# A change to a kernel

A Trainium2 kernel in raw Bass. Each change is traced through the code before it is run; then its result is given, and at the end why.

## The inputs

From the reference program:

~~~python
D_MODEL = 1024
BATCH = 1
SEQ = 1024
DEPTH = 1
DEC_BATCH = 8
DEC_SEQ = 4
PAST_LEN = 4096
PAGE_SIZE = 128
HEAD_DIM = 64
N_HEADS_A = 8
N_KV_A = 4
GQA_GROUP = N_HEADS_A // N_KV_A
N_HEADS_B = 8
DILATED_BRANCHES = ((128, 1), (512, 4), (2048, 16))
MAX_WINDOW = 2048
Q_BLOCK = 128
D_FF = 2816
CONV_W = 3
PLE_DIM = 256
RMS_EPS = 1e-6
NEG_INF = -1e30
ATTN_SCALE = HEAD_DIM ** -0.5
WIDTH_A_Q = N_HEADS_A * HEAD_DIM
WIDTH_A_KV = N_KV_A * HEAD_DIM
WIDTH_B = N_HEADS_B * HEAD_DIM
D_MIX = WIDTH_A_Q + WIDTH_B
D_IN = WIDTH_A_Q + 2 * WIDTH_A_KV + N_HEADS_A + 3 * WIDTH_B
SPLIT_POINTS = (WIDTH_A_Q,
                WIDTH_A_Q + WIDTH_A_KV,
                WIDTH_A_Q + 2 * WIDTH_A_KV,
                WIDTH_A_Q + 2 * WIDTH_A_KV + N_HEADS_A,
                WIDTH_A_Q + 2 * WIDTH_A_KV + N_HEADS_A + WIDTH_B,
                WIDTH_A_Q + 2 * WIDTH_A_KV + N_HEADS_A + 2 * WIDTH_B)
kernel_name = 'hymba_fox_dilated_convffn_step'
def setup_inputs(seed: int = 0) -> dict:
    key = jax.random.key(seed)
    ks = iter(jax.random.split(key, 40))
    nrm = lambda shape, scale: scale * jax.random.normal(next(ks), shape, jnp.float32)
    gain = lambda: 1.0 + nrm((DEPTH, D_MODEL), 0.1)
    n_pages = PAST_LEN // PAGE_SIZE
    n_pool = (DEC_BATCH * n_pages * 5) // 4
    win_len = min(MAX_WINDOW, PAST_LEN)
    perm = jax.random.permutation(next(ks), n_pool)
    page_table = perm[:DEC_BATCH * n_pages].reshape(DEC_BATCH, n_pages).astype(jnp.int32)
    return {
        'x_prompt': nrm((BATCH, SEQ, D_MODEL), 1.0),
        'x_sample': nrm((DEC_BATCH, DEC_SEQ, D_MODEL), 1.0),
        'p_prompt': nrm((DEPTH, BATCH, SEQ, PLE_DIM), 1.0),
        'p_sample': nrm((DEPTH, DEC_BATCH, DEC_SEQ, PLE_DIM), 1.0),
        'cache_fox_k': nrm((DEPTH, n_pool, PAGE_SIZE, N_KV_A, HEAD_DIM), 1.0),
        'cache_fox_v': nrm((DEPTH, n_pool, PAGE_SIZE, N_KV_A, HEAD_DIM), 1.0),
        'cache_fox_logf': jax.nn.log_sigmoid(2.5 + nrm((DEPTH, n_pool, PAGE_SIZE, N_HEADS_A), 1.0)),
        'cache_win_k': nrm((DEPTH, DEC_BATCH, win_len, N_HEADS_B, HEAD_DIM), 1.0),
        'cache_win_v': nrm((DEPTH, DEC_BATCH, win_len, N_HEADS_B, HEAD_DIM), 1.0),
        'state_conv': nrm((DEPTH, DEC_BATCH, CONV_W - 1, 2 * D_FF), 1.0),
        'page_table': page_table,
        'g_attn_pre': gain(),
        'w_in': nrm((DEPTH, D_MODEL, D_IN), D_MODEL ** -0.5),
        'b_forget': jax.random.uniform(next(ks), (DEPTH, N_HEADS_A), jnp.float32, 1.0, 4.0),
        'w_out': nrm((DEPTH, D_MIX, D_MODEL), D_MIX ** -0.5),
        'g_attn_post': gain(),
        'g_ffn_pre': gain(),
        'w_up': nrm((DEPTH, D_MODEL, 2 * D_FF), D_MODEL ** -0.5),
        'conv_w': nrm((DEPTH, CONV_W, 2 * D_FF), CONV_W ** -0.5),
        'conv_b': nrm((DEPTH, 2 * D_FF), 0.01),
        'w_down': nrm((DEPTH, D_FF, D_MODEL), D_FF ** -0.5),
        'g_ffn_post': gain(),
        'g_ple': gain(),
        'w_ple_gate': nrm((DEPTH, D_MODEL, D_MODEL), D_MODEL ** -0.5),
        'w_ple': nrm((DEPTH, PLE_DIM, D_MODEL), PLE_DIM ** -0.5),
    }
def setup_inputs(seed=0):
    import zlib
    import numpy as np
    out = dict(_drawn_inputs(seed))
    spreads = {}
    factors = {'conv_b': 7.087, 'g_ple': 4.817}
    for name, (base, spread) in spreads.items():
        noise = np.random.default_rng([zlib.crc32(name.encode()), seed]).standard_normal(out[name].shape)
        drawn = base * np.exp(spread * noise) if base else spread * noise
        out[name] = __import__('jax').numpy.asarray(drawn.astype(out[name].dtype))
    for name, factor in factors.items():
        out[name] = (out[name] * factor).astype(out[name].dtype)
    return out
~~~

## The kernel

This version passes the check below. Parts that the changes do not touch are left out, as marked.

~~~python
import numpy as np
import concourse.bass as bass
from concourse import mybir
from contextlib import ExitStack
F32 = mybir.dt.float32
F32R = mybir.dt.float32r
BF16 = mybir.dt.bfloat16
I32 = mybir.dt.int32
ALU = mybir.AluOpType
ACT = mybir.ActivationFunctionType
AX = mybir.AxisListType
ds = bass.ds
D_MODEL = 1024
SEQ = 1024
DEC_BATCH = 8
DEC_SEQ = 4
PAST_LEN = 4096
PAGE = 128
HEAD = 64
HEADS_A = 8
KV_A = 4
GROUP_A = HEADS_A // KV_A
HEADS_B = 8
WINDOW = 2048
D_FF = 2816
PLE = 256
EPS = 1e-6
SCALE = HEAD ** -0.5
NEG = -1e30
N_PAGES = PAST_LEN // PAGE
GROUPS = DEC_BATCH * N_PAGES // PAGE
P = 128
N_NEW = DEC_BATCH * DEC_SEQ
# ... lines 34 to 37 left out
NPT = SEQ // P
CH = 512
# ... lines 40 to 43 left out
DENSE_ROWS = 4
WIN_ROWS = DENSE_ROWS + (WINDOW - DENSE_ROWS * P) // (P * 16 // DEC_SEQ)
HALF = 2 * P
# ... lines 47 to 49 left out
def norm_and_project(nc, d, sh):
    with ExitStack() as ctx:
        sb = lambda n, s, t=F32: ctx.enter_context(nc.sbuf_tensor(n, s, t))
        pb = lambda n, s, t=F32: ctx.enter_context(nc.psum_tensor(n, s, t))
        sem = lambda n: nc.alloc_semaphore(n)
# ... lines 55 to 130 left out
        with nc.Block() as block:
            @block.sync
            def _(sp):
# ... lines 134 to 153 left out
                for c in range(NC):
                    for t in range(NT):
# ... lines 156 to 158 left out
                        for c0, cols, rows in destinations(c, t):
                            sp.dma_start(rows, z_out[:TILES[t][1], t % 3, c0:c0 + cols]).then_inc(stored[t % 3], 16)
# ... lines 161 to 165 left out
                sp.dma_start(d["fl_s"], sh["logf"][:N_NEW, NPT, :]).then_inc(lf_stored, 16)
# ... lines 167 to 170 left out
            def _(pool):
                nc.gpsimd.memset(sh["ident"][:, :], 0.0).then_inc(ident_ready, 1)
                pool.wait_ge(ident_ready, 1)
                nc.gpsimd.affine_select(out=sh["ident"][:, :], in_=sh["ident"][:, :], compare_op=ALU.not_equal,
                                        fill=1.0, base=0, pattern=[[-1, P]], channel_multiplier=1)\
                    .then_inc(ident_ready, 1)
            @block.scalar
            def _(act):
# ... lines 179 to 202 left out
                def log_forget():
# ... lines 204 to 208 left out
                    nc.scalar.activation(lf_tmp[:, :, :], lf_tmp[:, :, :], ACT.Ln, bias=1.0).then_inc(lf_act, 1)
# ... lines 210 to 229 left out
            def _(dve):
# ... lines 231 to 236 left out
                def norm_tile(t):
                    n = TILES[t][1]
                    dve.wait_ge(squared, t + 1)
                    nc.vector.tensor_scalar(rms[:n, t:t + 1], mean_sq[:n, t:t + 1], 1.0 / D_MODEL, EPS,
                                            ALU.mult, ALU.add).then_inc(mean_ready, 1)
# ... lines 242 to 248 left out
                    nc.vector.scalar_tensor_tensor(out=x_norm[:n, t % 2, :], in0=x_in[:n, t % 2, :],
                                                   scalar=rstd[:n, t:t + 1], in1=gain[:n, :],
                                                   op0=ALU.mult, op1=ALU.mult).then_inc(normed, 1)
# ... lines 252 to 336 left out
def build_tables(nc, d, sh):
# ... lines 338 to 348 stand in the diff
        p_within = ctx.enter_context(nc.psum_tensor("t_p_within", [P, HEADS_A, NPT], F32))
# ... lines 350 to 365 stand in the diff
                                        fill=0.0, base=0, pattern=[[1, P]], channel_multiplier=-1).then_inc(pool_step, 1)
                nc.gpsimd.affine_select(out=sh["mask_bf"][:, :], in_=sh["mask_bf"][:, :], compare_op=ALU.is_ge,
# ... lines 368 to 374 stand in the diff
            @block.vector
            def _(dve):
                steps = [0]
                def chained(ins):
# ... lines 379 to 399 stand in the diff
                chained(nc.vector.memset(carry[:, :, :], 1.0))
                chained(nc.vector.memset(carry[:, :, 0:1], 0.0))
                dve.wait_ge(sums_ready, 1)
                chained(nc.vector.tensor_copy(totals[:, :, :], p_totals[:, :, :]))
                flat = lambda a: a[:, :, :].rearrange("p h t -> p (h t)")
# ... lines 405 to 414 stand in the diff
    PAIRS = 4
    UNITS = 2 * NPT
    ALL = PAIRS * UNITS
    ORDER = QB_ORDER
    COPIES = 2 // NK
    TILE0 = 0 if kind == "A" else CH // P
    col0 = 0 if kind == "A" else CH
    with ExitStack() as ctx:
        n_ = kind.lower() + "_"
        sb = lambda n, s, t=F32: ctx.enter_context(nc.sbuf_tensor(n_ + n, s, t))
        pb = lambda n, s, t=F32: ctx.enter_context(nc.psum_tensor(n_ + n, s, t))
        sem = lambda n: nc.alloc_semaphore(n_ + n)
# ... lines 427 to 442 left out
        p_scores = pb("p_scores", [P, 2, SEQ])
# ... lines 444 to 452 left out
        normed = sem("normed")
# ... lines 454 to 459 stand in the diff
            stack_events += [("bias", h, half) for h in range(2) for half in range(2)]
        NS = len(stack_events)
        def unit(u):
            i, v = divmod(u, UNITS)
# ... lines 464 to 469 left out
        for u in range(ALL):
# ... lines 471 to 488 left out
        def evacuate(eng, e, copy):
            eng.wait_ge(turned, e + 1)
            if len(events[e]) == 3:
# ... lines 492 to 495 left out
                ins = copy(probs_t[:, block % 2, b0:b0 + nb, h, :],
                           p_turn[:, e % 2, 0:nb * P].rearrange("p (b q) -> p b q", q=P))
            else:
                i, what, h, half = events[e]
                to = {"q": q_t, "kh": kh_t, "kl": kl_t, "bias": bias}[what]
                ins = copy(to[:, i % 2, h, half * CH:(half + 1) * CH], p_turn[:, e % 2, :])
            ins.then_inc(turn_act if e % 2 == 0 else turn_dve, 1)
        with nc.Block() as block:
            @block.sync
            def _(sp):
                kv = ("fk_p", "fv_p") if kind == "A" else ("wk_p", "wv_p")
                for i in range(PAIRS):
                    if i >= 1:
                        sp.wait_ge(high_ready, 2 * i)
                        sp.wait_ge(low_ready, 2 * i)
                    sp.dma_start(q_raw[:, :, :, :].rearrange("p t h e -> p t (h e)"),
                                 d["q_scratch"][0:SEQ, col0 + i * P:col0 + (i + 1) * P]
                                 .rearrange("(t p) e -> p t e", p=P)).then_inc(q_loaded, 16)
                    sp.dma_start(k_raw[:, :, :, :].rearrange("p t h e -> p t (h e)"),
                                 d[kv[0]][:, i * KW:(i + 1) * KW].rearrange("(t p) e -> p t e", p=P))\
                        .then_inc(k_loaded, 16)
                    if i >= 1:
                        sp.wait_ge(v_loaded, 16 * COPIES * i)
                    if i >= 2:
                        sp.wait_ge(weighed, NPT * (i - 1))
                    for c in range(COPIES):
# ... lines 522 to 530 stand in the diff
                                       .rearrange("b (j o) -> (b j) o", o=1)).then_inc(ids_loaded, 16)
                    pool.wait_ge(ids_loaded, 16 * GROUPS)
                    for g in range(GROUPS):
                        nc.gpsimd.indirect_dma_start(
                            out=sh["pages"][:, g, :], out_offset=None,
# ... lines 536 to 541 stand in the diff
                    act.wait_ge(q_loaded, 16 * (i + 1))
                    if i >= 1:
# ... lines 544 to 546 left out
                def split_k(i):
                    act.wait_ge(k_loaded, 16 * (i + 1))
                    for t in range(2):
                        ins = nc.scalar.activation(k_high[:, :, :, t, :].bitcast(F32R), k_raw[:, :, :, :], ACT.Copy)
                    ins.then_inc(high_ready, 1)
# ... lines 552 to 557 left out
                def read_out(n):
                    i, _, qb, _ = unit(2 * n)
                    act.wait_ge(weighed, n + 1)
                    for h in range(2):
                        part = slice(h * HEAD, (h + 1) * HEAD)
                        ins = nc.scalar.activation(sh["rows_t"][part, TILE0 + i, qb * P:(qb + 1) * P],
                                                   p_out[part, n % 2, h * P:(h + 1) * P], ACT.Copy)
                    ins.then_inc(out_read, 1)
# ... lines 566 to 568 left out
                    evacuate(act, e, nc.scalar.copy)
                for u in range(ALL + 2):
# ... lines 571 to 576 stand in the diff
                            split_k(i + 1)
                    if u >= 2:
# ... lines 579 to 583 left out
                for n in range((ALL + 1 - 5) // 2 + 1, ALL // 2):
                    read_out(n)
            @block.vector
            def _(dve):
# ... lines 588 to 592 left out
                def split_k(i):
                    dve.wait_ge(high_ready, 2 * i + 2)
                    for t in range(2):
                        ins = nc.vector.tensor_tensor(k_low[:, :, :, t, :].bitcast(F32R), k_raw[:, :, :, :],
                                                      k_high[:, :, :, t, :], ALU.subtract)
                    ins.then_inc(low_ready, 1)
                def make_bias(i, h):
                    if kind == "A":
                        ins = nc.vector.tensor_tensor(
                            diag[:, h], sh["ident"][:, None, :].broadcast_to([P, NPT, P]),
                            sh["neg_c"][:, 2 * i + h, :][:, :, None].broadcast_to([P, NPT, P]), ALU.mult)
                    else:
                        ins = nc.vector.scalar_tensor_tensor(
# ... lines 606 to 608 left out
                    ins.then_inc(diag_ready, 1)
# ... lines 610 to 623 left out
                def normalise(u):
# ... lines 625 to 628 left out
                    nc.vector.tensor_scalar(probs[:, u % 4, 0:n], probs[:, u % 4, 0:n], recip[:, u % 4:u % 4 + 1],
                                            None, ALU.mult).then_inc(normed, 1)
# ... lines 631 to 636 left out
                for u in range(ALL + 2):
                    i, v = divmod(u, UNITS)
                    if u < ALL:
# ... lines 640 to 645 stand in the diff
                        if v == 2:
                            split_k(i + 1)
                        if v in (4, 6):
                            if v == 4 and kind == "A":
# ... lines 650 to 656 left out
            def _(pe):
                def stack(e):
# ... lines 659 to 668 left out
                    src = {"q": q_parts, "kh": k_high, "kl": k_low}[what]
# ... lines 670 to 674 left out
                def score(u):
# ... lines 676 to 681 left out
                    for c0 in range(0, n, CH):
                        c1 = min(n, c0 + CH)
                        masked = kind == "A" and c1 == n
# ... lines 685 to 734 left out
def sample_tables(nc, d, sh):
    SEQS = DEC_BATCH // GROUPS
    RUNS = GROUPS * HEADS_A * SEQS
    with ExitStack() as ctx:
        sb = lambda n, s, t=F32: ctx.enter_context(nc.sbuf_tensor("c_" + n, s, t))
        pb = lambda n, s, t=F32: ctx.enter_context(nc.psum_tensor("c_" + n, s, t))
        sem = lambda n: nc.alloc_semaphore("c_" + n)
        pages, pages_loaded = sh["pages"], sh["pages_loaded"]
        by_pos = sb("by_pos", [P, GROUPS, HEADS_A, P])
        totals = sb("totals", [P, RUNS, N_PAGES])
        sums = sb("sums", [P, RUNS, N_PAGES])
        carry = sb("carry", [P, RUNS, N_PAGES])
        same = sb("same", [N_NEW, N_NEW])
        own = sb("own", [N_NEW, DEC_BATCH])
# ... lines 749 to 802 stand in the diff
                    pe.wait_ge(pages_loaded[g], 16)
                    for h in range(HEADS_A):
                        e = g * HEADS_A + h
                        last = nc.tensor.transpose(p_big[:, e * P:(e + 1) * P], pages[:, g, h::HEADS_A],
                                                   sh["ident"][:, :])
                last.then_inc(pe_step, 1)
                pe.wait_ge(act_step, 1)
                for m, out in ((sh["ones"], p_sum), (sh["tri"], p_big)):
                    for j in range(4):
                        last = nc.tensor.matmul(out[:, j * CH:(j + 1) * CH], m[:, :],
                                                by_pos[:, :, :, :].rearrange("p g h n -> p (g h n)")[:, j * CH:(j + 1) * CH],
# ... lines 814 to 820 stand in the diff
            def _(act):
# ... lines 822 to 829 stand in the diff
                def chained(ins):
                    steps[0] += 1
                    ins.then_inc(dve_step, 1)
                    dve.wait_ge(dve_step, steps[0])
# ... lines 834 to 838 left out
                flat = lambda a: a[:, :, :].rearrange("p r n -> p (r n)")
                chained(nc.vector.tensor_tensor_scan(flat(sums), flat(carry), flat(totals), 0.0, ALU.mult, ALU.add))
                chained(nc.vector.tensor_tensor(totals[:, :, :], totals[:, :, :], sums[:, :, :], ALU.subtract))
                dve.wait_ge(pe_step, 3)
                view = "p (g h b) n -> p g h b n"
                tot_v = totals[:, :, :].rearrange(view, g=GROUPS, h=HEADS_A)
                sum_v = sums[:, :, :].rearrange(view, g=GROUPS, h=HEADS_A)
                in_v = p_big[:, :].rearrange("p (g h b n) -> p g h b n", g=GROUPS, h=HEADS_A, n=N_PAGES)
                for g in range(GROUPS):
                    for b in range(SEQS):
                        last = nc.vector.tensor_tensor(
# ... lines 850 to 856 stand in the diff
                        own[:, None, g * SEQS:(g + 1) * SEQS].broadcast_to([N_NEW, HEADS_A, SEQS]), ALU.mult)
                chained(last)
                chained(nc.vector.tensor_reduce(past_sum[:, :], past[:, :, :], AX.X, ALU.add))
# ... lines 860 to 895 stand in the diff
    ROWS = N_PAGES // 2 if A else WIN_ROWS
    KEYSETS = N_PAGES if A else WIN_ROWS
    PAIRS = KV_A // 2 if A else HEADS_B // 2
    G = GROUP_A if A else 1
    QC = 2 * G * DEC_SEQ
    QN = PAIRS * QC
    KW = PAIRS * P
    HALVES = KW // HALF
    col0 = 0 if A else CH
    TURNS = DEC_BATCH // 2
    with ExitStack() as ctx:
        n_ = "d" + kind.lower() + "_"
        sb = lambda n, s, t=F32: ctx.enter_context(nc.sbuf_tensor(n_ + n, s, t))
        pb = lambda n, s, t=F32: ctx.enter_context(nc.psum_tensor(n_ + n, s, t))
        sem = lambda n: nc.alloc_semaphore(n_ + n)
# ... lines 911 to 953 left out
        def load_pages(eng, i, b, cache):
            keys = cache == "cache_fox_k"
            for r0 in range(0, ROWS, BATCH):
                n = b * ROWS + r0
                if keys:
                    eng.wait_ge(turned, 2 * ROWS * i + n + BATCH)
                    eng.sem_inc(spare, 1)
                elif r0 == 0:
                    eng.wait_ge(weighed, 2 * i + b + 1)
                    eng.sem_inc(spare, 1)
# ... lines 964 to 966 left out
                for e in range(2 * BATCH):
# ... lines 968 to 970 left out
                    src = d[cache][0].rearrange("n s h e -> n s (h e)")[ds(ids[e], 1)].rearrange("o s e -> (o s) e")
                    eng.dma_start(dst, src).then_inc(done, 16)
        def load_window(eng, i, b, cache):
# ... lines 974 to 978 left out
            eng.sem_inc(spare, 1)
            src = d[cache][0].rearrange("b s h e -> b s (h e)")[ds(2 * i + b, 1)].rearrange("o s e -> (o s) e")
            for c in range(ROWS):
                if c < DENSE_ROWS:
                    r0 = WINDOW - (DENSE_ROWS - c) * P
                    rows = src[r0:r0 + P, :]
                else:
                    r0 = (c - DENSE_ROWS) * CH
# ... lines 987 to 996 left out
        with nc.Block() as block:
            @block.sync
            def _(sp):
                if A:
                    sp.dma_start(table[:, :], d["page_table"].rearrange("(o b) j -> o (b j)", o=1)).then_inc(table_loaded, 16)
                sp.dma_start(q_in[:, :], d["q_scratch"][SEQ:TOK, col0:col0 + CH]).then_inc(setup_loaded, 16)
                sp.dma_start(k_new[:, :], d["fk_s" if A else "wk_s"]).then_inc(setup_loaded, 16)
# ... lines 1004 to 1014 left out
                sp.wait_ge(out_ready, 2 + DEC_BATCH)
                for h in range(QN // DEC_SEQ):
                    f, c0 = divmod(h // G * HEAD, HALF)
                    sp.dma_start(d["mix_scratch"][SEQ:TOK, col0 + h * HEAD:col0 + (h + 1) * HEAD]
                                 .rearrange("(b t) e -> t b e", t=DEC_SEQ),
                                 out_all[h * DEC_SEQ:(h + 1) * DEC_SEQ, :, f, c0:c0 + HEAD]).then_inc(stored, 16)
                sp.wait_ge(stored, 16 * (QN // DEC_SEQ))
            @block.gpsimd
            def _(pool):
                nc.gpsimd.memset(v_in[:, :, :, :, HALF:], 1.0)
                nc.gpsimd.memset(v_new[:, :, HALF:], 1.0).then_inc(ones_ready, 1)
                if A:
                    pool.wait_ge(table_loaded, 16)
                with pool.Fori(0, TURNS) as i:
                    def spread(ready, src, dst, op, done, b):
                        pool.wait_ge(ready, 2 * i + b + 1)
                        pool.sem_inc(spare, 1)
                        nc.gpsimd.partition_all_reduce(dst[:, b], src[:, b], P, op).then_inc(done, 1)
                    if A:
                        load_pages(pool, i, 0, "cache_fox_v")
                    spread(maxed, part_max, all_max, RMAX, max_spread, 0)
                    if A:
                        load_pages(pool, i, 1, "cache_fox_v")
                    spread(maxed, part_max, all_max, RMAX, max_spread, 1)
            @block.tensor
            def _(pe):
                pe.sem_inc(turned, K_RING)
                pe.sem_inc(scored, 2)
                pe.sem_inc(weighed, 2)
# ... lines 1044 to 1098 left out
            def _(act):
                act.sem_inc(turn_act, 1)
                with act.Fori(0, TURNS) as i:
                    def evacuate(n):
                        act.wait_ge(turned, K_RING + 2 * ROWS * i + n + 1)
                        nc.scalar.copy(k_t[:, n % 2, :], p_turn[:, n % 2, :]).then_inc(turn_act, 1)
                    def exp(b):
                        act.wait_ge(shifted, 2 * i + b + 1)
                        act.wait_ge(weighed, 2 * i + b + 1)
                        nc.scalar.activation(probs[:, b], logits[:, b], ACT.Exp).then_inc(exped, 1)
                    for n in range(2 * ROWS):
                        if n == ROWS + ROWS // 2 + 1:
                            exp(0)
                        if n % 2 == 0:
                            evacuate(n)
                    exp(1)
# ... lines 1115 to 1188 left out
PIECE = TOK // 3
# ... lines 1190 to 1200 left out
        sb = lambda n, s, t=F32: ctx.enter_context(nc.sbuf_tensor("o_" + n, s, t))
        pb = lambda n, s, t=F32: ctx.enter_context(nc.psum_tensor("o_" + n, s, t))
        sem = lambda n: nc.alloc_semaphore("o_" + n)
# ... lines 1204 to 1269 left out
            def _(pool):
                nc.gpsimd.memset(sum_sq[:, :, :], 0.0).then_inc(added, 1)
                for n in range(NP * KT):
                    q = n % NP
                    pool.wait_ge(squared, n + 1)
                    pool.wait_ge(added, n + 1)
                    nc.gpsimd.tensor_tensor(sum_sq[:, q, :], sum_sq[:, q, :], square[:, n % 2, :], ALU.add)\
                        .then_inc(added, 1)
                pool.wait_ge(turn_read, NT + 1)
                pool.wait_ge(rstd_ready, 1)
                add_scaled(pool, nc.gpsimd, PIECES[0], scaled_pool, 0)
# ... lines 1281 to 1364 left out
            def _(dve):
                nc.vector.memset(sh["eps"][:, :], EPS).then_inc(eps_ready, 1)
                def split_w(m):
                    dve.wait_ge(w_hi_ready, m + 1)
                    nc.vector.tensor_tensor(w_lo[:, m % SLOTS], w_raw[:, m % SLOTS], w_hi[:, m % SLOTS].bitcast(F32),
                                            ALU.subtract).then_inc(w_lo_ready, 1)
                split_w(0)
                for k in range(KT):
                    dve.wait_ge(mix_hi_ready, k + 1)
                    nc.vector.tensor_tensor(mix_lo[:, k, :], sh["rows_t"][:, k, :], mix_hi[:, k, :].bitcast(F32),
                                            ALU.subtract).then_inc(mix_lo_ready, 1)
                for m in range(1, KT):
                    split_w(m)
                dve.wait_ge(turn_read, NT + 1)
                for n, q in enumerate(PIECES):
                    dve.wait_ge(rms_ready, n + 1)
                    nc.vector.reciprocal(sum_sq[:, q, :], sum_sq[:, q, :]).then_inc(rstd_ready, 1)
                    dve.wait_ge(rstd_ready, n + 1)
                    if n > 0:
                        add_scaled(dve, nc.vector, q, scaled_dve, KT * (n - 1))
# ... lines 1385 to 1393 left out
        sb = lambda n, s, t=F32: ctx.enter_context(nc.sbuf_tensor("f_" + n, s, t))
        pb = lambda n, s, t=F32: ctx.enter_context(nc.psum_tensor("f_" + n, s, t))
        sem = lambda n: nc.alloc_semaphore("f_" + n)
# ... lines 1397 to 1409 left out
        before = sb("before", [P, UT, 2 + STATE])
# ... lines 1411 to 1815 left out
def embed_and_store(nc, d, sh):
    IT = PLE // P
    with ExitStack() as ctx:
        sb = lambda n, s, t=F32: ctx.enter_context(nc.sbuf_tensor("g_" + n, s, t))
        pb = lambda n, s, t=F32: ctx.enter_context(nc.psum_tensor("g_" + n, s, t))
        sem = lambda n: nc.alloc_semaphore("g_" + n)
# ... lines 1822 to 1848 left out
        with nc.Block() as block:
# ... lines 1850 to 1991 left out
            def _(dve):
# ... lines 1993 to 2010 left out
                def normalise(q):
                    for k in range(KT):
# ... lines 2013 to 2015 left out
                        nc.vector.scalar_tensor_tensor(out=xn[:, n % 2, :], in0=piece(x_t, k, q),
                                                       scalar=gains[:, 3, k:k + 1], in1=rms[:, q, :],
                                                       op0=ALU.mult, op1=ALU.mult).then_inc(xn_ready, 1)
# ... lines 2019 to 2050 left out
def hymba_step(nc, d, stages=9):
    with ExitStack() as ctx:
        def tensors(stack, shapes):
            return {n: stack.enter_context(nc.sbuf_tensor(n, s, (t or [F32])[0])) for n, (s, *t) in shapes.items()}
        sh = tensors(ctx, {"ident": ([P, P],), "ones": ([P, P],), "logf": ([P, NT, HEADS_A],)})
        first = nc.snapshot_sems()
        norm_and_project(nc, d, sh)
# ... lines 2058 to 2064 stand in the diff
            with ExitStack() as prompt:
                sh |= tensors(prompt, {"dist": ([P, SEQ],), "log_count": ([P, SEQ],), "neg_c": ([P, HEADS_A, NPT],)})
                if stages >= 2:
                    build_tables(nc, d, sh)
# ... lines 2069 to 2078 stand in the diff
                    sample_attention(nc, d, sh, "B")
        nc.clear_and_free_semaphores(nc.allocated_since(first))
# ... lines 2081 to 2089 left out
_OUTS = [('y_p', (1, SEQ, D_MODEL)), ('y_s', (DEC_BATCH, DEC_SEQ, D_MODEL)),
# ... lines 2091 to 2132 left out
~~~

## The check

Each version is built for the chip and then run in the instruction-level simulator with its race detector on. The run must end, and the outputs must be finite and agree with the reference within bounds. A version can fail by a data race, a semaphore race, a deadlock, NaN or inf, wrong values, a read of memory that it has not written, or a refusal by the build. The simulator fills memory that was never written with NaN and refuses most reads of bytes that still belong to an earlier tile.

## Change 1, to the kernel above

~~~diff
--- before.py
+++ after.py
@@ -338,11 +338,6 @@
     with ExitStack() as ctx:
         sb = lambda n, s, t=F32: ctx.enter_context(nc.sbuf_tensor(n, s, t))
         sem = lambda n: nc.alloc_semaphore(n)
-        dist_i = sb("t_dist_i", [P, SEQ], I32)
-        bits_i = sb("t_bits_i", [P, SEQ], I32)
-        near = sb("t_near", [P, SEQ])
-        count = sb("t_count", [P, SEQ])
-        term = sb("t_term", [P, SEQ])
         carry = sb("t_carry", [P, HEADS_A, NPT])
         totals = sb("t_totals", [P, HEADS_A, NPT])
         sums = sb("t_sums", [P, HEADS_A, NPT])
@@ -350,16 +345,14 @@
         p_totals = ctx.enter_context(nc.psum_tensor("t_p_totals", [P, HEADS_A, NPT], F32))
         pool_step = sem("t_pool_step")
         dve_step = sem("t_dve_step")
-        act_step = sem("t_act_step")
         sums_ready = sem("t_sums_ready")
         with nc.Block() as block:
             @block.gpsimd
             def _(pool):
-                nc.gpsimd.iota(dist_i[:, :], pattern=[[-1, SEQ]], base=SEQ - P, channel_multiplier=1).then_inc(pool_step, 1)
                 nc.gpsimd.memset(sh["ones"][:, :], 1.0).then_inc(pool_step, 1)
                 nc.gpsimd.memset(sh["ident_bf"][:, :], 0.0).then_inc(pool_step, 1)
                 nc.gpsimd.memset(sh["mask_bf"][:, :], 0.0).then_inc(pool_step, 1)
-                pool.wait_ge(pool_step, 4)
+                pool.wait_ge(pool_step, 3)
                 nc.gpsimd.affine_select(out=sh["ident_bf"][:, :], in_=sh["ident_bf"][:, :], compare_op=ALU.not_equal,
                                         fill=1.0, base=0, pattern=[[-1, P]], channel_multiplier=1).then_inc(pool_step, 1)
                 nc.gpsimd.affine_select(out=sh["tri"][:, :], in_=sh["ones"][:, :], compare_op=ALU.is_ge,
@@ -368,7 +361,7 @@
                                         fill=NEG, base=0, pattern=[[-1, P]], channel_multiplier=1).then_inc(pool_step, 1)
             @block.tensor
             def _(pe):
-                pe.wait_ge(pool_step, 6)
+                pe.wait_ge(pool_step, 5)
                 lf = sh["logf"][:, 0:NPT, :].rearrange("p t h -> p h t")
                 nc.tensor.matmul(p_within[:, :, :], sh["tri"][:, :], lf, start=True, stop=True)
                 nc.tensor.matmul(p_totals[:, :, :], sh["ones"][:, :], lf, start=True, stop=True).then_inc(sums_ready, 1)
@@ -379,21 +372,6 @@
                     steps[0] += 1
                     ins.then_inc(dve_step, 1)
                     dve.wait_ge(dve_step, steps[0])
-                dve.wait_ge(pool_step, 1)
-                chained(nc.vector.tensor_copy(sh["dist"][:, :], dist_i[:, :]))
-                chained(nc.vector.tensor_scalar(count[:, :], sh["dist"][:, :], 128.0, None, ALU.is_le))
-                for n, reach in ((3, 512.0), (15, 2048.0)):
-                    chained(nc.vector.tensor_scalar(bits_i[:, :], dist_i[:, :], n, None, ALU.bitwise_and))
-                    chained(nc.vector.tensor_scalar(near[:, :], bits_i[:, :], 0.0, None, ALU.is_equal))
-                    chained(nc.vector.scalar_tensor_tensor(out=term[:, :], in0=sh["dist"][:, :], scalar=reach,
-                                                           in1=near[:, :], op0=ALU.is_le, op1=ALU.mult))
-                    chained(nc.vector.tensor_tensor(count[:, :], count[:, :], term[:, :], ALU.add))
-                chained(nc.vector.scalar_tensor_tensor(out=count[:, :], in0=sh["dist"][:, :], scalar=0.0,
-                                                       in1=count[:, :], op0=ALU.is_ge, op1=ALU.mult))
-                chained(nc.vector.tensor_scalar(near[:, :], count[:, :], 1.0, None, ALU.max))
-                dve.wait_ge(act_step, 1)
-                chained(nc.vector.tensor_scalar(term[:, :], count[:, :], 0.0, NEG, ALU.is_equal, ALU.mult))
-                chained(nc.vector.tensor_tensor(sh["log_count"][:, :], near[:, :], term[:, :], ALU.add))
                 for h in range(HEADS_B):
                     last = nc.vector.memset(sh["neg_slope"][:, h:h + 1], -2.0 ** (-8.0 * (h + 1) / HEADS_B))
                 chained(last)
@@ -405,10 +383,82 @@
                 chained(nc.vector.tensor_tensor_scan(flat(sums), flat(carry), flat(totals), 0.0, ALU.mult, ALU.add))
                 chained(nc.vector.tensor_tensor(totals[:, :, :], totals[:, :, :], sums[:, :, :], ALU.subtract))
                 chained(nc.vector.tensor_tensor(sh["neg_c"][:, :, :], totals[:, :, :], p_within[:, :, :], ALU.subtract))
-            @block.scalar
-            def _(act):
-                act.wait_ge(dve_step, 12)
-                nc.scalar.activation(near[:, :], near[:, :], ACT.Ln).then_inc(act_step, 1)
+def key_tables(nc, sh, kind, scratch, steps_done, measured, masked, clamped, logged):
+    g_ = nc.gpsimd
+    dist_i, dist, near, term, count = (scratch[n] for n in ("dist_i", "dist", "near", "term", "count"))
+    def pool_part(pool):
+        steps = [0]
+        def chained(ins):
+            steps[0] += 1
+            ins.then_inc(steps_done, 1)
+            pool.wait_ge(steps_done, steps[0])
+        if kind == "A":
+            chained(g_.iota(dist_i, pattern=[[-1, SEQ]], base=SEQ - P, channel_multiplier=1))
+        else:
+            new, win = sh["new_mask"], [[0, HEADS_B], [1, DEC_SEQ]]
+            res_i, new_dist_i, new_dist = scratch["res_i"], scratch["new_dist_i"], scratch["new_dist"]
+            rows = lambda a, r0, r1: a[:, r0 * HEADS_B * DEC_SEQ:r1 * HEADS_B * DEC_SEQ]\
+                .rearrange("p (r h j) -> p r h j", h=HEADS_B, j=DEC_SEQ)
+            chained(g_.memset(new[:, :, :, :], 0.0))
+            chained(g_.iota(rows(dist_i, 0, DENSE_ROWS), pattern=[[-P, DENSE_ROWS]] + win, base=DENSE_ROWS * P,
+                            channel_multiplier=-1))
+            chained(g_.iota(rows(dist_i, DENSE_ROWS, WIN_ROWS),
+                            pattern=[[-CH, WIN_ROWS - DENSE_ROWS], [0, HEADS_B], [DEC_SEQ, DEC_SEQ]],
+                            base=WINDOW, channel_multiplier=-DEC_SEQ))
+            chained(g_.iota(rows(res_i, 0, WIN_ROWS), pattern=[[0, WIN_ROWS], [0, HEADS_B], [-1, DEC_SEQ]], base=P,
+                            channel_multiplier=1))
+            chained(g_.iota(new_dist_i, pattern=[[DEC_SEQ, DEC_BATCH]] + win, base=0, channel_multiplier=-1))
+            chained(g_.affine_select(out=new[:, :, :, :], in_=new[:, :, :, :], compare_op=ALU.is_ge, fill=NEG, base=0,
+                                     pattern=[[DEC_SEQ, DEC_BATCH]] + win, channel_multiplier=-1))
+            chained(g_.affine_select(out=new[:, :, :, :], in_=new[:, :, :, :], compare_op=ALU.is_ge, fill=NEG, base=0,
+                                     pattern=[[-DEC_SEQ, DEC_BATCH], [0, HEADS_B], [0, DEC_SEQ]], channel_multiplier=1))
+            chained(g_.affine_select(out=sh["new_count"][:, :, :, :], in_=new[:, :, :, :], compare_op=ALU.not_equal,
+                                     fill=float(np.log(3.0)), base=0, pattern=[[DEC_SEQ, DEC_BATCH]] + win,
+                                     channel_multiplier=-1))
+            chained(g_.tensor_copy(new_dist, new_dist_i))
+        pool.sem_inc(measured, 1)
+        chained(g_.tensor_copy(dist, dist_i))
+        pool.wait_ge(masked, 1)
+        chained(g_.tensor_scalar(count, dist, 128.0, None, ALU.is_le))
+        for n, reach in ((3, 512.0), (15, 2048.0)):
+            chained(g_.tensor_scalar(near, scratch[f"low_{n}"], 0.0, None, ALU.is_equal))
+            chained(g_.tensor_scalar(term, dist, reach, None, ALU.is_le))
+            chained(g_.tensor_tensor(term, term, near, ALU.mult))
+            chained(g_.tensor_tensor(count, count, term, ALU.add))
+        if kind == "A":
+            chained(g_.tensor_scalar(term, dist, 0.0, None, ALU.is_ge))
+            chained(g_.tensor_tensor(count, count, term, ALU.mult))
+        else:
+            c0 = DENSE_ROWS * HEADS_B * DEC_SEQ
+            chained(g_.tensor_scalar(term, scratch["low_res"], 0.0, None, ALU.is_equal))
+            chained(g_.tensor_tensor(count[:, c0:], count[:, c0:], term[:, c0:], ALU.mult))
+        chained(g_.tensor_scalar(near, count, 1.0, None, ALU.max))
+        pool.sem_inc(clamped, 1)
+        chained(g_.tensor_scalar(term, count, 0.0, NEG, ALU.is_equal, ALU.mult))
+        pool.wait_ge(logged, 1)
+        if kind == "A":
+            chained(g_.tensor_tensor(sh["log_count"][:, :], near, term, ALU.add))
+            return
+        chained(g_.tensor_tensor(count, near, term, ALU.add))
+        for h in range(HEADS_B):
+            view = lambda a: a.rearrange("p (r h j) -> p r h j", h=HEADS_B, j=DEC_SEQ)[:, :, h, :]
+            new_view = lambda a: a[:, :, h, :]
+            chained(g_.tensor_scalar(view(term), view(dist), sh["neg_slope"][:, h:h + 1], None, ALU.mult))
+            chained(g_.tensor_tensor(sh["win_bias"][:, :, h, :], view(term), view(count), ALU.add))
+            chained(g_.tensor_scalar(new_view(new_dist), new_view(new_dist), sh["neg_slope"][:N_NEW, h:h + 1], None,
+                                     ALU.mult))
+            chained(g_.tensor_tensor(sh["new_bias_b"][:, :, h, :], new_view(new_dist),
+                                     sh["new_count"][:, :, h, :], ALU.add))
+    def dve_part(dve):
+        dve.wait_ge(measured, 1)
+        masks = [("low_3", dist_i, 3), ("low_15", dist_i, 15)] + ([("low_res", scratch["res_i"], 3)] if kind == "B" else [])
+        for name, src, mask in masks:
+            ins = nc.vector.tensor_scalar(scratch[name], src, mask, None, ALU.bitwise_and)
+        ins.then_inc(masked, 1)
+    def act_part(act):
+        act.wait_ge(clamped, 1)
+        nc.scalar.activation(near, near, ACT.Ln).then_inc(logged, 1)
+    return pool_part, act_part, dve_part
 def prompt_attention(nc, d, sh, kind):
     NK = 1 if kind == "A" else 2
     KW = NK * HEAD
@@ -454,6 +504,19 @@
         weighed = sem("weighed")
         out_read = sem("out_read")
         ids_loaded = sem("ids_loaded")
+        if kind == "A":
+            flat = lambda n, t=F32: sb(n, [P, SEQ], t)[:, :]
+            scratch = {"dist": sh["dist"][:, :]}
+        else:
+            flat = lambda n, t=F32: sb(n, [P, WIN_ROWS * HEADS_B * DEC_SEQ], t)[:, :]
+            scratch = {"dist": flat("table_dist"), "res_i": flat("res_i", I32),
+                       "low_res": flat("low_res", I32)}
+            for n, t in (("new_dist_i", I32), ("new_dist", F32)):
+                scratch[n] = sb(n, [N_NEW, DEC_BATCH, HEADS_B, DEC_SEQ], t)[:, :, :, :]
+        scratch |= {"dist_i": flat("dist_i", I32), "low_3": flat("low_3", I32), "low_15": flat("low_15", I32), "near": flat("near"),
+                    "term": flat("term"), "count": flat("count")}
+        pool_tables, act_tables, dve_tables = key_tables(nc, sh, kind, scratch, sem("table_steps"), sem("measured"),
+                                                         sem("masked"), sem("clamped"), sem("logged"))
         stack_events = [("q", h, half) for h in range(2) for half in range(2)]
         stack_events += [(part, h, half) for part in ("kh", "kl") for h in range(NK) for half in range(2)]
         if kind == "A":
@@ -522,9 +585,9 @@
                         sp.dma_start(v_raw[:, i % 2, :, c * KW:(c + 1) * KW],
                                      d[kv[1]][:, i * KW:(i + 1) * KW].rearrange("(t p) e -> p t e", p=P))\
                             .then_inc(v_loaded, 16)
-            if kind == "B":
-                @block.gpsimd
-                def _(pool):
+            @block.gpsimd
+            def _(pool):
+                if kind == "B":
                     seqs = DEC_BATCH // GROUPS
                     for g in range(GROUPS):
                         pool.dma_start(sh["page_ids"][:, g:g + 1], d["page_table"][g * seqs:(g + 1) * seqs, :]
@@ -536,6 +599,7 @@
                             in_=d["cache_fox_logf"][0].rearrange("n s h -> n (s h)"),
                             in_offset=bass.IndirectOffsetOnAxis(ap=sh["page_ids"][:, g:g + 1], axis=0),
                             bounds_check=d["cache_fox_logf"].shape[1] - 1).then_inc(sh["pages_loaded"][g], 16)
+                pool_tables(pool)
             @block.scalar
             def _(act):
                 def split_q(i):
@@ -571,6 +635,8 @@
                     if u < ALL:
                         exp(u)
                         i, v = divmod(u, UNITS)
+                        if u == ALL - UNITS:
+                            act_tables(act)
                         if v == 0 and i + 1 < PAIRS:
                             split_q(i + 1)
                         if v == 1 and i + 1 < PAIRS:
@@ -640,6 +706,8 @@
                         bias_unit(u)
                     if 1 <= u <= ALL:
                         normalise(u - 1)
+                    if u == UNITS:
+                        dve_tables(dve)
                     if i + 1 < PAIRS:
                         if v == 1:
                             split_q(i + 1)
@@ -749,54 +817,25 @@
         past = sb("past", [N_NEW, HEADS_A, DEC_BATCH])
         past_sum = sb("past_sum", [N_NEW, HEADS_A])
         neg_new = sb("neg_new", [N_NEW, HEADS_A])
-        dist_i = sb("dist_i", [P, WIN_ROWS, HEADS_B, DEC_SEQ], I32)
-        bits_i = sb("bits_i", [P, WIN_ROWS, HEADS_B, DEC_SEQ], I32)
-        res_i = sb("res_i", [P, WIN_ROWS, HEADS_B, DEC_SEQ], I32)
-        dist = sb("dist", [P, WIN_ROWS, HEADS_B, DEC_SEQ])
-        near = sb("near", [P, WIN_ROWS, HEADS_B, DEC_SEQ])
-        term = sb("term", [P, WIN_ROWS, HEADS_B, DEC_SEQ])
-        count = sb("count", [P, WIN_ROWS, HEADS_B, DEC_SEQ])
-        new_dist_i = sb("new_dist_i", [N_NEW, DEC_BATCH, HEADS_B, DEC_SEQ], I32)
-        new_dist = sb("new_dist", [N_NEW, DEC_BATCH, HEADS_B, DEC_SEQ])
         p_big = pb("p_big", [P, 4 * CH])
         p_sum = pb("p_sum", [P, 4 * CH])
-        clamped = sem("clamped")
         pool_step, dve_step, act_step, pe_step = sem("pool_step"), sem("dve_step"), sem("act_step"), sem("pe_step")
         with nc.Block() as block:
             @block.gpsimd
             def _(pool):
                 g_ = nc.gpsimd
-                new, win = sh["new_mask"], [[0, HEADS_B], [1, DEC_SEQ]]
-                g_.memset(new[:, :, :, :], 0.0).then_inc(pool_step, 1)
                 g_.memset(same[:, :], 1.0).then_inc(pool_step, 1)
                 g_.memset(own[:, :], 1.0).then_inc(pool_step, 1)
-                g_.iota(dist_i[:, 0:DENSE_ROWS], pattern=[[-P, DENSE_ROWS]] + win, base=DENSE_ROWS * P,
-                        channel_multiplier=-1).then_inc(pool_step, 1)
-                g_.iota(dist_i[:, DENSE_ROWS:], pattern=[[-CH, WIN_ROWS - DENSE_ROWS], [0, HEADS_B], [DEC_SEQ, DEC_SEQ]],
-                        base=WINDOW, channel_multiplier=-DEC_SEQ).then_inc(pool_step, 1)
-                g_.iota(res_i[:, :], pattern=[[0, WIN_ROWS], [0, HEADS_B], [-1, DEC_SEQ]], base=P,
-                        channel_multiplier=1).then_inc(pool_step, 1)
-                g_.iota(new_dist_i[:, :], pattern=[[DEC_SEQ, DEC_BATCH]] + win, base=0,
-                        channel_multiplier=-1).then_inc(pool_step, 1)
-                pool.wait_ge(pool_step, 7)
-                g_.affine_select(out=new[:, :, :, :], in_=new[:, :, :, :], compare_op=ALU.is_ge, fill=NEG, base=0,
-                                 pattern=[[DEC_SEQ, DEC_BATCH]] + win, channel_multiplier=-1).then_inc(pool_step, 1)
-                pool.wait_ge(pool_step, 8)
-                g_.affine_select(out=new[:, :, :, :], in_=new[:, :, :, :], compare_op=ALU.is_ge, fill=NEG, base=0,
-                                 pattern=[[-DEC_SEQ, DEC_BATCH], [0, HEADS_B], [0, DEC_SEQ]], channel_multiplier=1)\
-                    .then_inc(pool_step, 1)
+                pool.wait_ge(pool_step, 2)
                 g_.affine_select(out=same[:, :], in_=same[:, :], compare_op=ALU.is_ge, fill=0.0, base=0,
                                  pattern=[[1, N_NEW]], channel_multiplier=-1).then_inc(pool_step, 1)
                 g_.affine_select(out=own[:, :], in_=own[:, :], compare_op=ALU.is_ge, fill=0.0, base=0,
                                  pattern=[[-DEC_SEQ, DEC_BATCH]], channel_multiplier=1).then_inc(pool_step, 1)
-                pool.wait_ge(pool_step, 11)
+                pool.wait_ge(pool_step, 4)
                 g_.affine_select(out=same[:, :], in_=same[:, :], compare_op=ALU.is_ge, fill=0.0, base=0,
                                  pattern=[[-DEC_SEQ, DEC_BATCH], [0, DEC_SEQ]], channel_multiplier=1).then_inc(pool_step, 1)
                 g_.affine_select(out=own[:, :], in_=own[:, :], compare_op=ALU.is_ge, fill=0.0, base=DEC_SEQ - 1,
                                  pattern=[[DEC_SEQ, DEC_BATCH]], channel_multiplier=-1).then_inc(pool_step, 1)
-                g_.affine_select(out=sh["new_count"][:, :, :, :], in_=new[:, :, :, :], compare_op=ALU.not_equal,
-                                 fill=float(np.log(3.0)), base=0, pattern=[[DEC_SEQ, DEC_BATCH]] + win,
-                                 channel_multiplier=-1).then_inc(pool_step, 1)
             @block.tensor
             def _(pe):
                 for g in range(GROUPS):
@@ -814,7 +853,7 @@
                                                 start=True, stop=True)
                     last.then_inc(pe_step, 1)
                 pe.wait_ge(dve_step, 2)
-                pe.wait_ge(pool_step, 13)
+                pe.wait_ge(pool_step, 6)
                 nc.tensor.matmul(p_sum[:N_NEW, 0:HEADS_A], same[:, :], sh["logf"][:N_NEW, NPT, :],
                                  start=True, stop=True).then_inc(pe_step, 1)
             @block.scalar
@@ -822,8 +861,6 @@
                 act.wait_ge(pe_step, 1)
                 nc.scalar.copy(by_pos[:, :, :, :].rearrange("p g h n -> p (g h n)"),
                                p_big[:, :]).then_inc(act_step, 1)
-                act.wait_ge(clamped, 1)
-                nc.scalar.activation(near[:, :], near[:, :], ACT.Ln).then_inc(act_step, 1)
             @block.vector
             def _(dve):
                 steps = [0]
@@ -850,7 +887,7 @@
                             sh["neg_c_past"][:, g * SEQS + b, :, :].rearrange("p n h -> p h n"),
                             tot_v[:, g, :, b, :], in_v[:, g, :, b, :], ALU.subtract)
                 chained(last)
-                dve.wait_ge(pool_step, 13)
+                dve.wait_ge(pool_step, 6)
                 for g in range(GROUPS):
                     last = nc.vector.tensor_tensor(
                         past[:, :, g * SEQS:(g + 1) * SEQS], sum_v[:N_NEW, g, :, :, N_PAGES - 1],
@@ -860,36 +897,9 @@
                 dve.wait_ge(pe_step, 4)
                 chained(nc.vector.scalar_tensor_tensor(out=neg_new[:, :], in0=p_sum[:N_NEW, 0:HEADS_A], scalar=-1.0,
                                                        in1=past_sum[:, :], op0=ALU.mult, op1=ALU.subtract))
-                dve.wait_ge(pool_step, 14)
                 for b in range(DEC_BATCH):
                     last = nc.vector.tensor_tensor(sh["new_bias_a"][:, b], sh["new_mask"][:, b],
                                                    neg_new[:, :, None].broadcast_to([N_NEW, HEADS_A, DEC_SEQ]), ALU.add)
-                chained(last)
-                chained(nc.vector.tensor_copy(dist[:, :], dist_i[:, :]))
-                chained(nc.vector.tensor_scalar(count[:, :], dist[:, :], 128.0, None, ALU.is_le))
-                flat = lambda a: a[:, :, :, :].rearrange("p r h j -> p (r h j)")
-                for n, reach in ((3, 512.0), (15, 2048.0)):
-                    chained(nc.vector.tensor_scalar(bits_i[:, :], dist_i[:, :], n, None, ALU.bitwise_and))
-                    chained(nc.vector.tensor_scalar(term[:, :], bits_i[:, :], 0.0, None, ALU.is_equal))
-                    chained(nc.vector.scalar_tensor_tensor(out=flat(near), in0=flat(dist), scalar=reach,
-                                                           in1=flat(term), op0=ALU.is_le, op1=ALU.mult))
-                    chained(nc.vector.tensor_tensor(count[:, :], count[:, :], near[:, :], ALU.add))
-                chained(nc.vector.tensor_scalar(bits_i[:, :], res_i[:, :], 3, None, ALU.bitwise_and))
-                chained(nc.vector.tensor_scalar(term[:, :], bits_i[:, :], 0.0, None, ALU.is_equal))
-                chained(nc.vector.tensor_tensor(count[:, DENSE_ROWS:], count[:, DENSE_ROWS:], term[:, DENSE_ROWS:],
-                                                ALU.mult))
-                nc.vector.tensor_scalar(near[:, :], count[:, :], 1.0, None, ALU.max).then_inc(clamped, 1)
-                chained(nc.vector.tensor_scalar(term[:, :], count[:, :], 0.0, NEG, ALU.is_equal, ALU.mult))
-                dve.wait_ge(act_step, 2)
-                chained(nc.vector.tensor_tensor(count[:, :], near[:, :], term[:, :], ALU.add))
-                chained(nc.vector.tensor_copy(new_dist[:, :], new_dist_i[:, :]))
-                for h in range(HEADS_B):
-                    nc.vector.scalar_tensor_tensor(out=sh["win_bias"][:, :, h, :], in0=dist[:, :, h, :],
-                                                   scalar=sh["neg_slope"][:, h:h + 1], in1=count[:, :, h, :],
-                                                   op0=ALU.mult, op1=ALU.add)
-                    last = nc.vector.scalar_tensor_tensor(out=sh["new_bias_b"][:, :, h, :], in0=new_dist[:, :, h, :],
-                                                          scalar=sh["neg_slope"][:N_NEW, h:h + 1],
-                                                          in1=sh["new_count"][:, :, h, :], op0=ALU.mult, op1=ALU.add)
                 chained(last)
 def sample_attention(nc, d, sh, kind):
     A = kind == "A"
@@ -2058,7 +2068,10 @@
         sh |= tensors(ctx, {"rows_t": ([P, KT, TOK],), "gains": ([P, 4, KT],), "taps": ([P, 4, UT],), "eps": ([P, 1],)})
         sh["pages_loaded"] = [nc.alloc_semaphore(f"pages_loaded{g}") for g in range(GROUPS)]
         with ExitStack() as attention:
+            rows = [N_NEW, DEC_BATCH, HEADS_A, DEC_SEQ]
             sh |= tensors(attention, {
+                "win_bias": ([P, WIN_ROWS, HEADS_B, DEC_SEQ],),
+                "new_mask": (rows,), "new_count": (rows,), "new_bias_a": (rows,), "new_bias_b": (rows,),
                 "page_ids": ([P, GROUPS], I32), "pages": ([P, GROUPS, PAGE * HEADS_A],),
                 "tri": ([P, P],), "ident_bf": ([P, P], BF16), "mask_bf": ([P, P], BF16),
                 "neg_slope": ([P, HEADS_B],)})
@@ -2069,10 +2082,7 @@
                     prompt_attention(nc, d, sh, "A")
                     prompt_attention(nc, d, sh, "B")
             with ExitStack() as sample:
-                rows = [N_NEW, DEC_BATCH, HEADS_A, DEC_SEQ]
-                sh |= tensors(sample, {
-                    "neg_c_past": ([P, DEC_BATCH, N_PAGES, HEADS_A],), "win_bias": ([P, WIN_ROWS, HEADS_B, DEC_SEQ],),
-                    "new_mask": (rows,), "new_count": (rows,), "new_bias_a": (rows,), "new_bias_b": (rows,)})
+                sh |= tensors(sample, {"neg_c_past": ([P, DEC_BATCH, N_PAGES, HEADS_A],)})
                 if stages >= 3:
                     sample_tables(nc, d, sh)
                     sample_attention(nc, d, sh, "A")
~~~

### Trace

1. Hunks, in order.
   - `build_tables`: drops five `t_` scratch tensors, `act_step`, the `dist_i` iota, the DVE distance chain and the scalar block. `pool_step` waits go 4→3 and 6→5.
   - New `key_tables`: returns pool, act and dve closures using `steps_done, measured, masked, clamped, logged`.
   - `prompt_attention`: scratch and five semaphores per kind. The gpsimd block now exists for both kinds and ends in `pool_tables(pool)`. `act_tables` goes at `u == ALL - UNITS`, `dve_tables` at `u == UNITS`.
   - `sample_tables`: loses window scratch, `clamped`, the new-mask work and the bias chain. `pool_step` waits go 7/11/13 to 2/4/6.
   - `hymba_step`: `win_bias`, `new_mask`, `new_count`, `new_bias_a`, `new_bias_b` move to the attention stack.

2. `build_tables` counts. Three memsets (`ones`, `ident_bf`, `mask_bf`) bring `pool_step` to 3, and `pool.wait_ge(pool_step, 3)` requires all three. The `ident_bf` select makes 4 and the `tri` select 5. PE reads `tri` and `ones` after `pe.wait_ge(pool_step, 5)`. Could a mask select supply that fifth count before `tri`? It is issued after `tri`, and GpSimd's queue is strict FIFO by the Trainium skill's PSUM page. That page's sibling warns of cores running apart, but an instruction's completion requires all eight cores and each core takes instructions in order. So 5 covers `tri`.

3. Removed waits in the same block. `dve.wait_ge(pool_step, 1)` guarded only `dist_i`, and `dve.wait_ge(act_step, 1)` guarded only `near`; both readers are gone. The one waiter on an absolute `dve_step` value, `act.wait_ge(dve_step, 12)`, went with the scalar block. `chained` numbers itself from `steps[0]`, so the remaining chain starts at 1 with the `neg_slope` memsets. `carry`, `totals` and `sums` are still declared.

4. Kind A handshake. Pool: iota makes `steps_done` 1, waited, then `pool.sem_inc(measured, 1)`. Does this sequencer increment run ahead of the iota? No: `pool.wait_ge(steps_done, steps[0])` stands before it and the iota's increment fires on completion. DVE at u=16 waits `measured`≥1, writes `low_3` and `low_15` from `dist_i`, and increments `masked` on the second. DVE is FIFO, so the first write is also finished. Pool meanwhile only reads `dist_i` (the copy to `dist`). It reads `low_3` after `pool.wait_ge(masked, 1)`. No unordered pair here.

5. Ln handshake. `near = max(count, 1)` is chained, then `clamped` rises. ACT at u=48 waits 1 and rewrites `near` in place, then `logged`. Between these, Pool writes `term` from `count`, neither of which ACT touches. Pool reads `near` only after `pool.wait_ge(logged, 1)`. Each of the four handshake semaphores gets one increment from one engine, and `steps_done` gets Pool increments one at a time with a wait after each.

6. Deadlock question. UNITS = 2·8 = 16, ALL = 64. DVE's u=16 wait needs only Pool's beginning. ACT's u=48 wait needs Pool's middle, which needs DVE's u=16 step. DVE reaching 16 needs ACT only around units 15 or 16, well before 48. Pool waits on nothing else in A but its own steps and `logged`, which ACT's u=48 step supplies. In B it first waits `ids_loaded` 16·GROUPS = 32, supplied by its own DMAs; the gathers are issued without a later `pool.wait_ge` for them in the printed lines. The graph has no cycle.

7. Values, kind A. The old `(dist <= reach) * near` is now `term = is_le`, `term *= near`, `count += term` for reaches 512 and 2048; `low_3` and `low_15` replace the reused `bits_i`. Then count is multiplied by `dist >= 0`. `near` is overwritten by the clamp, `term` by `is_equal 0 * NEG`, and the sum goes to `log_count`. Same formula. The Ln argument is at least 1, so no infinity.

8. Who reads `dist` and `log_count`? The visible A branch of `make_bias` uses `ident` and `neg_c`; the other branch is for B, which is called after A and builds its own Block. A's Pool stream ends with the `log_count` write inside A's Block. B's scratch uses its own `table_dist`, so `sh["dist"]` is not rewritten while B's `make_bias` uses it.

9. Values, kind B. WIN_ROWS = 4 + 1536/512 = 7, so a flat row is 7·32 = 224 elements. `rows(dist_i, 0, 4)` is columns 0:128 as [P,4,8,4], and `rows(dist_i, 4, 7)` is 128:224 as [P,3,8,4], matching patterns of 4 and 3 rows. Together with `res_i` rows 0 to 7, every element is written before `low_3`, `low_15` and `low_res`. c0 = 4·32 = 128, equal to the old `[:, DENSE_ROWS:]`. For h=0, a middle h=4 and h=7, `view(term)` is [P,7,4], equal to `win_bias[:, :, h, :]`; the eight slices are disjoint. `new_dist` is scaled in place once per h, again in disjoint slices. The old fused `dist*slope + count` becomes a multiply then an add with an fp32 intermediate.

10. New operands on GpSimd: all SBUF, none in PSUM. The bit operation is left on DVE with int32 in and out. `neg_slope[:, h:h+1]` is a [P,1] scalar operand; it was written in `build_tables`, in the enclosing attention stack. `neg_slope[:N_NEW]` matches the 32-row `new_dist`. The Trainium skill does not say which comparison ops GpSimd's `tensor_scalar` takes; they are ordinary elementwise work and nothing printed rejects them.

11. Cross-core reads on Pool: every Pool instruction in `key_tables` is `chained`, so the skill's GPSIMD warning about consecutive instructions is met outright.

12. `sample_tables`. Memsets of `same` and `own` give 2; first selects 4; second selects 6. PE waits 6 for `same`, DVE waits 6 for `own`. The dropped wait of 14 covered the old `new_count`; `new_mask`, still read for `new_bias_a`, was finished in B's Block. ACT's second step and the old wait `act_step` 2 leave together; PE's `act_step` 1 keeps its copy. The final `chained(last)` now follows `new_bias_a`. No printed use of `dist` or `clamped` remains there.

13. Space. A adds six tensors of 4 KiB = 24 KiB, and the moved tables add 896 + 4·1024 = 4992 bytes, about 29 KiB over the old A phase. B's scratch is nine 896-byte tensors plus two of 1 KiB, about 10 KiB. `rows_t` alone is 8·1056·4 = 33 KiB, and q, k, probability and bias tensors are declared in left-out lines, so the total against roughly 208 KiB cannot be formed. This stays the main open risk. Five more semaphores per kind, two fewer elsewhere, likewise cannot be totalled.

14. Weighing. No printed line gives an unordered access, a missing writer or a cycle. The riskiest new access is ACT's in-place Ln on Pool's `near`, closed by `pool.sem_inc(clamped, 1)` after a chained write and by `pool.wait_ge(logged, 1)`. If the version fails, a build refusal for SBUF space is the likeliest way. The forecast is a pass.

Verdict before the run: it passes the check (chance of passing: 78 in 100).

### Result

The version passed the check.

## Why change 1 passed

A near version was refused by the build:

~~~text
AssertionError: tensor_scalar on nc.gpsimd: op0=bitwise_and and op1=bypass must each be one of bypass, add, subtract, mult, max, min, is_equal, is_gt, is_ge, is_le, is_lt, the Pool engine's TENSOR_SCALAR op set (neuron-cc: NCC_IXCG966 "Instruction engine check failed (Pool)"; a bit-vector op pair is a Vector-engine-only form there, NCC_IBIR766). not_equal and the bit-vector ops run on nc.vector.tensor_scalar; divide, pow, mod and abs_max on neither engine's tensor_scalar
  line 582, in prompt_attention: @block.gpsimd
  line 596, in _: pool_tables(pool)
  line 422, in pool_part: nc_and(chained, bits_i, dist_i, n)
[cut]
~~~

From that version to this one (the hunks that bear on the fault; one other is left out):

~~~diff
--- before.py
+++ after.py
@@ -417,9 +417,10 @@
                                      channel_multiplier=-1))
             chained(g_.tensor_copy(new_dist, new_dist_i))
+        pool.sem_inc(measured, 1)
         chained(g_.tensor_copy(dist, dist_i))
+        pool.wait_ge(masked, 1)
         chained(g_.tensor_scalar(count, dist, 128.0, None, ALU.is_le))
         for n, reach in ((3, 512.0), (15, 2048.0)):
-            nc_and(chained, bits_i, dist_i, n)
-            chained(g_.tensor_scalar(near, bits_i, 0.0, None, ALU.is_equal))
+            chained(g_.tensor_scalar(near, scratch[f"low_{n}"], 0.0, None, ALU.is_equal))
             chained(g_.tensor_scalar(term, dist, reach, None, ALU.is_le))
             chained(g_.tensor_tensor(term, term, near, ALU.mult))
@@ -430,6 +431,5 @@
         else:
             c0 = DENSE_ROWS * HEADS_B * DEC_SEQ
-            nc_and(chained, bits_i, res_i, 3)
-            chained(g_.tensor_scalar(term, bits_i, 0.0, None, ALU.is_equal))
+            chained(g_.tensor_scalar(term, scratch["low_res"], 0.0, None, ALU.is_equal))
             chained(g_.tensor_tensor(count[:, c0:], count[:, c0:], term[:, c0:], ALU.mult))
         chained(g_.tensor_scalar(near, count, 1.0, None, ALU.max))
@@ -450,10 +450,14 @@
             chained(g_.tensor_tensor(sh["new_bias_b"][:, :, h, :], new_view(new_dist),
                                      sh["new_count"][:, :, h, :], ALU.add))
-    def nc_and(chained, out, in_, mask):
-        chained(g_.tensor_scalar(out, in_, mask, None, ALU.bitwise_and))
+    def dve_part(dve):
+        dve.wait_ge(measured, 1)
+        masks = [("low_3", dist_i, 3), ("low_15", dist_i, 15)] + ([("low_res", scratch["res_i"], 3)] if kind == "B" else [])
+        for name, src, mask in masks:
+            ins = nc.vector.tensor_scalar(scratch[name], src, mask, None, ALU.bitwise_and)
+        ins.then_inc(masked, 1)
     def act_part(act):
         act.wait_ge(clamped, 1)
         nc.scalar.activation(near, near, ACT.Ln).then_inc(logged, 1)
-    return pool_part, act_part
+    return pool_part, act_part, dve_part
 def prompt_attention(nc, d, sh, kind):
     NK = 1 if kind == "A" else 2
@@ -506,10 +510,12 @@
         else:
             flat = lambda n, t=F32: sb(n, [P, WIN_ROWS * HEADS_B * DEC_SEQ], t)[:, :]
-            scratch = {"dist": flat("table_dist"), "res_i": flat("res_i", I32)}
+            scratch = {"dist": flat("table_dist"), "res_i": flat("res_i", I32),
+                       "low_res": flat("low_res", I32)}
             for n, t in (("new_dist_i", I32), ("new_dist", F32)):
                 scratch[n] = sb(n, [N_NEW, DEC_BATCH, HEADS_B, DEC_SEQ], t)[:, :, :, :]
-        scratch |= {"dist_i": flat("dist_i", I32), "bits_i": flat("bits_i", I32), "near": flat("near"),
+        scratch |= {"dist_i": flat("dist_i", I32), "low_3": flat("low_3", I32), "low_15": flat("low_15", I32), "near": flat("near"),
                     "term": flat("term"), "count": flat("count")}
-        pool_tables, act_tables = key_tables(nc, sh, kind, scratch, sem("table_steps"), sem("clamped"), sem("logged"))
+        pool_tables, act_tables, dve_tables = key_tables(nc, sh, kind, scratch, sem("table_steps"), sem("measured"),
+                                                         sem("masked"), sem("clamped"), sem("logged"))
         stack_events = [("q", h, half) for h in range(2) for half in range(2)]
         stack_events += [(part, h, half) for part in ("kh", "kl") for h in range(NK) for half in range(2)]
@@ -701,4 +707,6 @@
                     if 1 <= u <= ALL:
                         normalise(u - 1)
+                    if u == UNITS:
+                        dve_tables(dve)
                     if i + 1 < PAIRS:
                         if v == 1:
~~~

The place most easily broken was the move of the distance chain from Vector to Pool, because that chain holds three bitwise ANDs: `dist_i` with 3 and 15, and in kind B `res_i` with 3.

The near version put them on Pool through `chained(g_.tensor_scalar(out, in_, mask, None, ALU.bitwise_and))`. The build refused it: `op0=bitwise_and` is outside Pool's TENSOR_SCALAR set. The call `nc_and(chained, bits_i, dist_i, n)` is the first bit operation, likely in kind A, which is built first. The rule comes from the message.

This version issues them in `dve_part` as `nc.vector.tensor_scalar(scratch[name], src, mask, None, ALU.bitwise_and)`. The forms left on Pool's `tensor_scalar` (`is_le`, `is_equal`, `is_ge`, `max`, `mult`) are all in the listed set.

Splitting the work adds a crossing, and it is ordered both ways. `pool.sem_inc(measured, 1)` follows a waited `chained` write of the integers, and `dve.wait_ge(measured, 1)` guards the reads. The last AND raises `masked`, and `pool.wait_ge(masked, 1)` precedes every read of `low_3`, `low_15` and `low_res`. Each mask has its own buffer, so none overwrites another, and the one increment, on the last AND, covers all of them because DVE's earlier ANDs are finished by then. The race detector accepted this. A chip run: not run.

The trace in hindsight. The forecast was right. Step 10 decided it with "The bit operation is left on DVE", and step 4 closed the crossing that this creates.

The recounted figures agree: WIN_ROWS 7, 224 elements, 896 bytes, 4992 bytes moved, nine scratch tensors plus two for B.

Step 10 left open which operations Pool takes; the message's list settles that. Step 13's open doubts on SBUF space and semaphore count are settled by the build. Step 6 on when Vector needs the scalar engine, and step 8 on the B branch of `make_bias`, rested on left-out lines; the pass shows no deadlock or race there.

To carry over. When an elementwise chain moves from Vector to Pool, check each `tensor_scalar` operation against Pool's allowed set; if a bitwise operation must stay on Vector, check that a semaphore orders its input and its result across the two engines.
